# A change to a kernel

A Trainium2 kernel in Tile. Each change is traced through the code before it is run; then its result is given, and at the end why.

## The inputs

From the reference program:

~~~python
D_MODEL = 1024
BATCH = 1
SEQ = 512
DEPTH = 1
HEAD_DIM = 64
N_HEADS_DSA = 8
N_HEADS_MOBA = 8
N_IDX_HEADS = 4
IDX_DIM = 64
DSA_TOPK = 256
MOBA_BLOCK = 256
MOBA_TOPK = 3
N_BUCKETS = 32
MAX_DISTANCE = 128
D_FF = 2816
Q_BLOCK = 128
MOBA_Q_CHUNK = 32
EPS = 1e-6
W_DSA = N_HEADS_DSA * HEAD_DIM
W_MOBA = N_HEADS_MOBA * HEAD_DIM
W_IDX_Q = N_IDX_HEADS * IDX_DIM
SPLIT_SIZES = (W_DSA, W_DSA, W_DSA, W_MOBA, W_MOBA, W_MOBA, W_IDX_Q, IDX_DIM, N_IDX_HEADS, 2 * D_MODEL)
SPLIT_POINTS = tuple(int(v) for v in np.cumsum(SPLIT_SIZES)[:-1])
D_IN = int(sum(SPLIT_SIZES))
kernel_name = 'hybrid_dsa_moba_gated_macaron'
_drawn_inputs = setup_inputs
def setup_inputs(seed: int = 0) -> dict:
    key = jax.random.key(seed)
    ks = jax.random.split(key, 20)
    f32 = jnp.float32
    L = DEPTH
    def dense(k, shape):
        return jax.random.normal(k, shape, f32) * (shape[-2] ** -0.5)
    def gain(k, shape):
        return 1.0 + 0.02 * jax.random.normal(k, shape, f32)
    return {
        'x': jax.random.normal(ks[0], (BATCH, SEQ, D_MODEL), f32),
        'ffn1_norm': gain(ks[1], (L, D_MODEL)),
        'ffn1_w_gu': dense(ks[2], (L, D_MODEL, 2 * D_FF)),
        'ffn1_w_down': dense(ks[3], (L, D_FF, D_MODEL)),
        'mix_norm': gain(ks[4], (L, D_MODEL)),
        'w_in': dense(ks[5], (L, D_MODEL, D_IN)),
        'b_gate': 0.1 * jax.random.normal(ks[6], (L, 2 * D_MODEL), f32),
        'q_norm_dsa': gain(ks[7], (L, HEAD_DIM)),
        'k_norm_dsa': gain(ks[8], (L, HEAD_DIM)),
        'q_norm_moba': gain(ks[9], (L, HEAD_DIM)),
        'k_norm_moba': gain(ks[10], (L, HEAD_DIM)),
        'w_branch_dsa': dense(ks[11], (L, W_DSA, D_MODEL)),
        'w_branch_moba': dense(ks[12], (L, W_MOBA, D_MODEL)),
        'w_out': dense(ks[13], (L, D_MODEL, D_MODEL)),
        'ffn2_norm': gain(ks[14], (L, D_MODEL)),
        'ffn2_w_gu': dense(ks[15], (L, D_MODEL, 2 * D_FF)),
        'ffn2_w_down': dense(ks[16], (L, D_FF, D_MODEL)),
        'rel_bias': 0.1 * jax.random.normal(ks[17], (N_BUCKETS, N_HEADS_DSA + N_HEADS_MOBA), f32),
    }
def setup_inputs(seed=0):
    import zlib
    import numpy as np
    out = dict(_drawn_inputs(seed))
    spreads = {}
    factors = {'ffn1_norm': 4.873,
     'mix_norm': 5.413,
     'b_gate': 8.0,
     'q_norm_dsa': 8.0,
     'k_norm_dsa': 8.0,
     'q_norm_moba': 8.0,
     'k_norm_moba': 8.0,
     'ffn2_norm': 7.302,
     'rel_bias': 5.91}
    for name, (base, spread) in spreads.items():
        noise = np.random.default_rng([zlib.crc32(name.encode()), seed]).standard_normal(out[name].shape)
        drawn = base * np.exp(spread * noise) if base else spread * noise
        out[name] = __import__('jax').numpy.asarray(drawn.astype(out[name].dtype))
    for name, factor in factors.items():
        out[name] = (out[name] * factor).astype(out[name].dtype)
    return out
~~~

## The kernel

This version passes the check below.

~~~python
import math
from contextlib import ExitStack
import numpy as np
import concourse.bass as bass
import concourse.tile as tile
from concourse import mybir
from concourse._compat import with_exitstack
from concourse.masks import make_identity
F32 = mybir.dt.float32
F32R = mybir.dt.float32r
AF = mybir.ActivationFunctionType
ALU = mybir.AluOpType
P = 128
S = 512
D = 1024
F = 2816
DH = 64
NB = 32
TOPK = 128
EPS = 1e-6
BIG = 1e30
NQ = S // P
KD = D // P
NF = F // P
TMPS, RAWS = 9, 2
AHEAD_A, AHEAD_B, GATES, GATES_B = 14, 14, 7, 3
PIN = (0, 20, 28, 31)
LAG = 11
SPIN = 10
HURRY = 200
EVERY = 2
C_QA, C_KA, C_VA, C_QB, C_KB, C_VB, C_QI, C_KI, C_G = 0, 512, 1024, 1536, 2048, 2560, 3072, 3328, 3396
U_QA, U_KA, U_QB, U_KB, U_QI, U_KI, U_G = 0, 4, 8, 12, 16, 18, 19
NOSYNC = mybir.DependencyInfo(mybir.DependencyClass.NoSync, mybir.DependencyReason.DATA)
def f32(ap):
    return ap.bitcast(F32)
@with_exitstack
def block_kernel(ctx, tc, x, gains, wgu1, wd1, w_in, w_v, wb_a, wb_b, w_out, wgu2, wd2, rel_bias, onehot, out):
    nc = tc.nc
    def pool(name, bufs=1, **kw):
        return ctx.enter_context(tc.tile_pool(name=name, bufs=bufs, **kw))
    cp = pool("const")
    sb = pool("sb")
    ps = pool("ps", space=bass.MemoryType.PSUM)
    dr = pool("dr", space=bass.MemoryType.DRAM)
    uid = [0]
    group = {"kind": None, "ops": [], "load": None}
    def table_op(kind, *a, **k):
        def after(prior, make):
            op = make()
            for x in prior:
                tc.add_manual_dep(op.ins, x.ins.name, NOSYNC, reason="table set")
            return op
        if group["kind"] != kind:
            prior, group["kind"], group["ops"], group["load"] = group["ops"][-16:], kind, [], None
            group["load"] = after(prior, lambda: nc.scalar.preload_act_table_set(kind))
        op = after([group["load"]], lambda: nc.scalar.activation(*a, **k))
        group["ops"].append(op)
        return op
    def sigmoid(*a, **k):
        table_op("sigmoid_and_others", *a, AF.Sigmoid, **k)
    def log_exp(out, src, fn, **k):
        table_op("natural_log_exp_and_others", out, src, fn, **k)
    ctx.enter_context(tc.manual_schedule(engines={mybir.EngineType.PE}))
    def T(tag, bufs, shape=(P, S), dt=F32, p=sb):
        uid[0] += 1
        return p.tile(list(shape), dt, tag=tag, name=f"{tag}{uid[0]}", bufs=bufs)
    def tmp(dt=F32):
        return T("tmp", TMPS, (P, S), dt)
    def mmps():
        return T("mm", 3, p=ps)
    def sps():
        return T("s", 2, p=ps)
    def tps():
        return T("pt", 2, p=ps)
    def wtiles(n):
        return (T(t, b, (P, 1024), dt)[:, 0:n] for t, b, dt in (("raw", RAWS, F32), ("whi", 3, F32R), ("wlo", 3, F32R)))
    def wsplit(raw, hi, lo, eng=nc.gpsimd):
        nc.scalar.activation(hi, raw, AF.Copy)
        eng.tensor_sub(lo, raw, f32(hi))
    def wunit(src):
        raw, hi, lo = wtiles(src.shape[1])
        nc.sync.dma_start(raw, src)
        wsplit(raw, hi, lo)
        return tuple(a.rearrange("p (k c) -> p k c", c=P) for a in (hi, lo))
    def mm3(pt, wh, wl, xh, xl, start, stop):
        nc.tensor.matmul(pt, wh, xh, start=start, stop=False)
        nc.tensor.matmul(pt, wh, xl, start=False, stop=False)
        nc.tensor.matmul(pt, wl, xh, start=False, stop=stop)
    def run(gen):
        for _ in gen:
            pass
    def together(gens):
        for _ in zip(*gens):
            pass
        for g in gens:
            run(g)
    def mmk(pt, w, xs):
        wh, wl = w
        n = wh.shape[1]
        for k in range(n):
            mm3(pt, wh[:, k, :], wl[:, k, :], xs[k][0], xs[k][1], k == 0, k == n - 1)
            yield
    def pair_a():
        return T("a", 16, (P, S), F32R), T("a", 16, (P, S), F32R)
    def split(dst, src):
        hi, lo = dst
        nc.scalar.activation(hi, src, AF.Copy)
        nc.vector.tensor_sub(lo, src, f32(hi))
        return dst
    HALF = (slice(0, DH), slice(DH, P))
    ident = cp.tile([P, P], F32, name="ident")
    make_identity(nc, ident)
    onesd = cp.tile([P, P], F32, name="onesd")
    nc.gpsimd.memset(onesd, 1.0 / D)
    bd = cp.tile([P, P], F32R, name="bd")
    nc.gpsimd.memset(f32(bd), 0.0)
    nc.gpsimd.memset(f32(bd)[0:DH, 0:DH], 1.0 / DH)
    nc.gpsimd.memset(f32(bd)[DH:P, DH:P], 1.0 / DH)
    idle = tmp()[:, 0:P]
    nc.vector.memset(idle, 0.0)
    warm = T("o", 1, p=ps)
    for _ in range(SPIN):
        nc.tensor.matmul(warm[:, 0:P], idle, idle, start=True, stop=True)
    G_N1, G_MIX, G_N2, G_BG, G_QA, G_KA, G_QB, G_KB = 0, 8, 16, 24, 40, 41, 42, 43
    gT = cp.tile([P, 44], F32, name="gT")
    nc.scalar.dma_start(gT, gains)
    epst = cp.tile([P, 1], F32, name="epst")
    nc.gpsimd.memset(epst, EPS)
    gqk = cp.tile([P, 4], F32, name="gqk")
    for i, f in enumerate((0.0625, -0.5, 0.0625, -0.5)):
        nc.gpsimd.tensor_scalar(gqk[:, i:i + 1], gT[:, G_QA + i:G_QA + i + 1], f, None, op0=ALU.mult)
    def blocks(a):
        return a.rearrange("p (t c) -> p t c", c=P)
    def rev(a):
        o = a[:, P - 1:P]
        return bass.AP(o.tensor, o.offset, [list(o.ap[0]), [P, NQ], [-1, P]])
    def gcol(i):
        return gT[:, i:i + 1]
    h = [cp.tile([P, S], F32, name=f"h{c}") for c in range(KD)]
    def scaled(c, g0, src):
        xh = T("x", 16, (P, S), F32R)
        xl = T("x", 16, (P, S), F32R)
        g = gcol(g0 + c)
        nc.scalar.activation(xh, src, AF.Copy, scale=g)
        nc.vector.scalar_tensor_tensor(xl, src, g, f32(xh), op0=ALU.mult, op1=ALU.subtract)
        return xh, xl
    def squares(c, ssum):
        if c == 0:
            nc.scalar.activation(ssum, h[c], AF.Square)
        else:
            sq = tmp()
            nc.scalar.activation(sq, h[c], AF.Square)
            nc.vector.tensor_add(ssum, ssum, sq)
    def norm_tile(c, g0, ssum):
        x2 = scaled(c, g0, h[c])
        squares(c, ssum)
        return x2
    def rsqrt_parts(v):
        y, b = tmp(), tmp()
        log_exp(y, v, AF.Ln, bias=epst)
        log_exp(y, y, AF.Exp, scale=-0.5)
        nc.scalar.activation(b, y, AF.Square)
        nc.vector.scalar_tensor_tensor(b, v, EPS, b, op0=ALU.add, op1=ALU.mult)
        return y, b
    def norm_r(ssum):
        p = tps()
        nc.tensor.matmul(p, onesd, ssum, start=True, stop=True)
        y, b = rsqrt_parts(p)
        r = T("R", 1)
        nc.vector.tensor_scalar(y, y, -0.5, None, op0=ALU.mult)
        nc.vector.scalar_tensor_tensor(r, b, -3.0, y, op0=ALU.add, op1=ALU.mult)
        return r
    PARTS = ((0, 8), (8, 8), (16, 6))
    whole, halves = (slice(0, S),), (slice(0, S // 2), slice(S // 2, S))
    def ffn(xs, wgu, wd, after, lead, halves=whole):
        tiles = []
        begun = [0]
        def start():
            f = begun[0]
            if f < NF:
                begun[0] += 1
                for pt, u in ((mmps(), f), (sps(), NF + f)):
                    tiles.append((pt, mmk(pt, wunit(wgu[u]), xs)))
        r = lead(tiles, start, begun)
        for f0, nf in PARTS:
            acts = []
            for f in range(f0, f0 + nf):
                if begun[0] <= f:
                    start()
                if f in hooks:
                    hooks.pop(f)()
                (pg, gg), (pu, gu) = tiles.pop(0), tiles.pop(0)
                run(gg)
                run(gu)
                g1, s, u1 = tmp(), tmp(), tmp()
                nc.vector.tensor_mul(g1, pg, r)
                sigmoid(s, g1)
                nc.vector.tensor_mul(u1, pu, r)
                nc.vector.tensor_mul(g1, g1, s)
                nc.vector.tensor_mul(u1, g1, u1)
                acts.append(split(pair_a(), u1))
            last = f0 + nf == NF
            for c in range(KD):
                w = wunit(wd[c][:, f0 * P:(f0 + nf) * P])
                for b in halves if last and c == KD - 1 else whole:
                    pd = mmps()[:, b]
                    run(mmk(pd, w, [[a[:, b] for a in x] for x in acts]))
                    nc.vector.scalar_tensor_tensor(h[c][:, b], pd, 0.5, h[c][:, b], op0=ALU.mult, op1=ALU.add)
                    if last:
                        after(c, b)
    xs1 = []
    ss1 = T("os", 1)
    def lead1(tiles, start, begun):
        ws = []
        for k in range(KD):
            nc.sync.dma_start(h[k], x[k * P:(k + 1) * P, :])
            if k % 2 == 0:
                pieces = [a.rearrange("p (k u c) -> p k u c", k=2, c=P) for a in wtiles(1024)]
            raw, hi, lo = (a[:, k % 2] for a in pieces)
            for i in range(2):
                nc.sync.dma_start(raw[:, 2 * i:2 * i + 2],
                                  wgu1[i * NF:i * NF + 2, :, k * P:(k + 1) * P].rearrange("u p c -> p u c"))
            ws.append((raw, hi, lo))
        pts = [f() for f in (mmps, mmps, sps, sps)]
        for k, (raw, hi, lo) in enumerate(ws):
            wsplit(raw, hi, lo, nc.vector)
            xs1.append(scaled(k, G_N1, h[k]))
            squares(k, ss1)
            if k == KD - 1:
                r = norm_r(ss1)
            for u, pt in enumerate(pts):
                mm3(pt, hi[:, u], lo[:, u], *xs1[k], k == 0, k == KD - 1)
        for u in (0, 2, 1, 3):
            tiles.append((pts[u], ()))
        begun[0] = 2
        start()
        return r
    tab = cp.tile([NB + 1, 16], F32, name="tab")
    nc.gpsimd.memset(tab, BIG)
    fd = dr.tile([16, 640], F32, name="fd")
    ohs = []
    def load_tables():
        nc.sync.dma_start(tab[0:NB, :], rel_bias)
        for i in range(2):
            ohs.append(tmp()[0:NB + 1, 0:320])
            nc.sync.dma_start(ohs[i], onehot[:, i * 320:(i + 1) * 320])
        nc.scalar.activation(tab[0:NB, :], tab[0:NB, :], AF.Copy, scale=-1.0)
    def make_tables():
        for i in range(2):
            p = tps()
            nc.tensor.matmul(p[0:16, 0:320], tab, ohs[i], start=True, stop=True)
            frev = tmp()[0:16, 0:320]
            nc.vector.tensor_copy(frev, p[0:16, 0:320])
            nc.sync.dma_start(fd[:, i * 320:(i + 1) * 320], frev)
    hooks = {4: load_tables, 6: make_tables}
    def bias_tile(hd):
        t = T("bias", 2)
        f0 = fd[hd:hd + 1, 0:S]
        nc.sync.dma_start(t, bass.AP(f0.tensor, f0.offset, [[1, P], [1, S]]))
        return t
    us = []
    ss2 = T("os", 1)
    ffn(xs1, wgu1, wd1, lambda c, b: us.append(norm_tile(c, G_MIX, ss2)), lead1)
    steps = [0]
    late = []
    def later(n, fn):
        late.append((steps[0] + n, fn))
    def tick():
        steps[0] += 1
        for x in [x for x in late if x[0] <= steps[0]]:
            late.remove(x)
            x[1]()
    def flush():
        while late:
            late.pop(0)[1]()
    def unit(src, xs, post):
        p = mmps()
        for _ in mmk(p, wunit(src), xs):
            tick()
            yield
        post(p)
    def proj(u, post):
        return unit(w_in[u], us, post)
    def ki_post(p):
        kx = tmp()
        nc.vector.tensor_mul(kx, p, r2)
        for b in HALF:
            nc.scalar.activation(ki[0][b, :], kx[0:DH, :], AF.Copy)
        for b in HALF:
            nc.vector.tensor_sub(ki[1][b, :], kx[0:DH, :], f32(ki[0])[0:DH, :])
        wx = tmp()
        nc.scalar.activation(blocks(wx)[DH:DH + 4], rev(kx)[DH:DH + 4], AF.Copy, scale=0.5)
        def tok():
            p = tps()
            for t in range(NQ):
                nc.tensor.transpose(p[:, t * 4:(t + 1) * 4], wx[DH:DH + 4, t * P:(t + 1) * P],
                                    ident[DH:DH + 4, DH:DH + 4])
            nc.vector.tensor_copy(wtok.rearrange("p t c -> p (t c)"), p[:, 0:16])
        later(9, tok)
    def qi_post(p):
        qx = tmp()
        nc.vector.tensor_mul(blocks(qx), rev(p), rev(r2))
        for e, b in enumerate(HALF):
            q = T("a", 16, (P, S), F32R)
            nc.scalar.activation(q[b, :], qx[b, :], AF.Copy)
            nc.vector.tensor_sub(q[HALF[1 - e], :], qx[b, :], f32(q)[b, :])
            qi.append(q)
    def qk_post(p, gain, isq, dst):
        q1 = tmp()
        nc.vector.tensor_mul(q1, p, r2)
        sq = tmp()
        sh, sl = tmp(F32R), tmp(F32R)
        nc.scalar.activation(sh, q1, AF.Square)
        nc.gpsimd.tensor_mul(sq, q1, q1)
        nc.gpsimd.tensor_sub(sl, sq, f32(sh))
        def norm():
            p2 = mmps()
            nc.tensor.matmul(p2, bd, sh, start=True, stop=False)
            nc.tensor.matmul(p2, bd, sl, start=False, stop=True)
            y, b = rsqrt_parts(p2)
            nc.vector.scalar_tensor_tensor(b, b, -3.0, y, op0=ALU.add, op1=ALU.mult)
            t = T("q" if isq else "k", 2, (P, 2, S), F32R)
            if isq:
                nc.vector.tensor_mul(blocks(y), rev(q1), rev(b))
                low = t
            else:
                nc.vector.tensor_mul(y, q1, b)
                low = T("kl", 2, (P, S), F32R)
            for e, h1 in enumerate(HALF):
                h2 = HALF[1 - e]
                g = gain[h1]
                nc.scalar.activation(t[h1, e, :], y[h1, :], AF.Copy, scale=g)
                if not isq:
                    nc.scalar.activation(t[h2, e, :], y[h1, :], AF.Copy, scale=g)
                nc.vector.scalar_tensor_tensor(t[h2, e, :] if isq else low[h1, :], y[h1, :], g, f32(t)[h1, e, :],
                                               op0=ALU.mult, op1=ALU.subtract)
            dst.extend([t] if isq else [t, low])
        later(LAG, norm)
    def v_units(br, j, dsts, bank=mmps):
        vs = []
        def post(t, p):
            for e, v in enumerate(vs):
                src = p[:, e * P:(e + 1) * P].rearrange("p (e d) -> p e d", e=2)
                nc.scalar.activation(v[:, t, :, 0, :], src, AF.Copy, scale=r2T[:, t:t + 1])
                nc.vector.scalar_tensor_tensor(v[:, t, :, 1, :], src, r2T[:, t:t + 1], f32(v)[:, t, :, 0, :],
                                               op0=ALU.mult, op1=ALU.subtract)
        ws = [wunit(w_v[4 * br + 2 * j + i]) for i in range(2)]
        wh, wl = ([a.rearrange("p k c -> p (k c)").rearrange("p (k c) -> p k c", k=4)[:, k] for a in w for k in range(4)]
                  for w in zip(*ws))
        for t in range(NQ):
            if t % 2 == 0:
                p = bank()
            o = p[:, (t % 2) * 256:(t % 2 + 1) * 256]
            b = slice(t * P, (t + 1) * P)
            for k in range(KD):
                mm3(o, us[k][0][:, b], us[k][1][:, b], wh[k], wl[k], k == 0, k == KD - 1)
                if k % 2:
                    tick()
                    yield
            if t == 1:
                vs.extend(T("v", 3, (P, NQ, 2, 2, DH), F32R) for _ in dsts)
                for v, dst in zip(vs, dsts):
                    dst.append(v.rearrange("p t e s d -> p t e (s d)"))
            if t % 2:
                post(t - 1, p[:, 0:256])
                post(t, o)
    def qk_units(br, pr, q, k):
        u = (U_QA, U_QB)[br] + pr
        g = 2 * br
        return [proj(u, lambda p: qk_post(p, gqk[:, g:g + 1], True, q)),
                proj(u + 4, lambda p: qk_post(p, gqk[:, g + 1:g + 2], False, k))]
    ki = [T("a", 16, (P, S), F32R) for _ in range(2)]
    qi = []
    wtok = cp.tile([P, NQ, 4], F32, name="wtok")
    WOFF = (0, 0, 256, 640)
    work = cp.tile([P, 1152], F32, name="work")
    def score(qt, hd):
        W = P * (qt + 1)
        acc = work[:, WOFF[qt]:WOFF[qt] + W]
        b = HALF[hd % 2]
        q = qi[hd][:, qt * P:(qt + 1) * P]
        p = sps()
        nc.tensor.matmul(p[:, 0:W], q, ki[0][:, 0:W], start=True, stop=False)
        nc.tensor.matmul(p[:, 0:W], q[b], ki[1][b, 0:W], start=False, stop=True)
        rl = tmp()
        with tc.high_priority(HURRY):
            nc.scalar.activation(rl[:, 0:W], p[:, 0:W], AF.Relu, scale=0.125)
        wc = wtok[:, qt, hd:hd + 1]
        if hd == 0:
            nc.vector.tensor_scalar(acc, rl[:, 0:W], wc, None, op0=ALU.mult)
        else:
            nc.vector.scalar_tensor_tensor(acc, rl[:, 0:W], wc, acc, op0=ALU.mult, op1=ALU.add)
        if hd == 3:
            dg = acc[:, qt * P:W]
            nc.gpsimd.affine_select(out=dg, in_=dg, pattern=[[-1, P]], compare_op=ALU.is_ge, fill=-3e38,
                                    base=P - 1, channel_multiplier=-1)
    def topk(qt):
        W = P * (qt + 1)
        acc = work[:, WOFF[qt]:WOFF[qt] + W]
        for i in range(TOPK // 8):
            m8 = T("m8", 4, (P, 8))
            op = nc.vector.max(out=m8, in_=acc)
            if i == 0:
                tc.add_manual_dep(op.ins, sums[PIN[qt]].ins.name, NOSYNC, reason="after the attention's own steps")
            nc.vector.match_replace(out=acc, in_to_replace=m8, in_values=acc, imm_value=-2e38)
        nc.vector.tensor_scalar(acc, acc, -2e38, BIG, op0=ALU.not_equal, op1=ALU.mult)
    PTW = 1664
    pts = [[cp.tile([P, PTW], F32R, name=f"pt{i}{j}") for j in range(2)] for i in range(2)]
    for i in range(2):
        for j in range(2):
            nc.gpsimd.memset(f32(pts[i][j])[:, 1408:1536], 0.0)
    sums = {}
    def attention(br, pairs, outs, extra):
        sel = br == 0
        bias, prob, tms, osum = {}, {}, {}, {}
        def table(hd):
            if hd < 8:
                bias[hd] = bias_tile(br * 8 + hd)
        def rows(qt):
            return T(f"l{qt}", 1, (P, P * (qt + 1)))
        def masks(i):
            if sel and i < 32 and i % 4:
                hd, qt = divmod(i, 4)
                W = P * (qt + 1)
                tms[i] = rows(qt)
                nc.gpsimd.tensor_add(tms[i], bias[hd][:, S - W:S], work[:, WOFF[qt]:WOFF[qt] + W])
        def logits(i):
            if i >= 32:
                return
            hd, qt = divmod(i, 4)
            if qt == 0:
                table(hd + 1)
            e = hd % 2
            b = HALF[e]
            (q,), (k, kl), _ = pairs[hd // 2]
            W = P * (qt + 1)
            N = max(W, 256)
            p = sps()
            qb = q[:, e, qt * P:(qt + 1) * P]
            nc.tensor.matmul(p[:, 0:N], qb, k[:, e, 0:N], start=True, stop=False)
            nc.tensor.matmul(p[:, 0:N], qb[b], kl[b, 0:N], start=False, stop=True)
            masks(i + 1)
            pe = tms.pop(i) if i in tms else rows(qt)
            st = T("st", 8, (P, 4))
            with tc.high_priority(HURRY):
                sums[i] = nc.vector.tensor_tensor_reduce(
                    out=pe, in0=p[:, 0:W], in1=pe if sel and qt else bias[hd][:, S - W:S],
                    scale=1.0, scalar=3e38, op0=ALU.add, op1=ALU.min, accum_out=st[:, 0:1])
                log_exp(pe, pe, AF.Exp, bias=st[:, 0:1], scale=-1.0, accum_out=st[:, 1:2])
                nc.vector.reciprocal(st[:, 2:3], st[:, 1:2])
                nc.vector.tensor_scalar(pe, pe, st[:, 2:3], None, op0=ALU.mult)
            prob[i] = pe
        def turn(i):
            hd, qt = divmod(i, 4)
            pe = prob.pop(i)
            pp = tps()
            for kt in range(qt + 1):
                nc.tensor.transpose(pp[:, kt * P:(kt + 1) * P], pe[:, kt * P:(kt + 1) * P], ident)
            def dst(a):
                o = a[:, qt * P + P - 1:qt * P + P]
                return bass.AP(o.tensor, o.offset, [list(o.ap[0]), [384, qt + 1], [-1, P]])
            src = pp[:, 0:(qt + 1) * P].rearrange("p (k c) -> p k c", c=P)
            pth, ptl = pts[hd % 2]
            nc.scalar.activation(dst(pth), src, AF.Copy)
            nc.vector.tensor_sub(dst(ptl), src, dst(f32(pth)))
        def values(hd):
            e = hd % 2
            v = pairs[hd // 2][2][0]
            pth, ptl = pts[hd % 2]
            po = T("o", 1, p=ps)
            for kt in range(NQ):
                q0 = min(kt, 2) * P
                c = 384 * kt + q0
                nc.tensor.matmul(po[:, q0:S], v[:, kt, e, :], pth[:, c:c + S - q0], start=kt == 0, stop=False)
                nc.tensor.matmul(po[:, q0:S], v[:, kt, e, :], ptl[:, c:c + S - q0], start=False, stop=kt == NQ - 1)
            if e == 0:
                osum[0] = T("os", 1)
            ot = tmp()
            with tc.high_priority(HURRY):
                nc.scalar.activation(ot[0:DH, :], po[DH:P, :], AF.Copy)
                nc.vector.tensor_add(osum[0][e * DH:(e + 1) * DH, :], po[0:DH, :], ot[0:DH, :])
            if e == 1:
                outs.append(split(pair_a(), osum[0]))
        table(0)
        logits(0)
        yield 2
        logits(1)
        yield 1
        for i in range(32):
            logits(i + 2)
            yield 1
            turn(i)
            yield 1
            if i % 4 == 1 and i > 4:
                values(i // 4 - 1)
            if extra and i % EVERY == 0:
                extra.pop(0)()
            yield 1
        yield 3
        values(7)
    def weave(att, filler, ahead):
        for _ in range(ahead):
            next(filler, None)
        for n in att:
            for _ in range(n):
                next(filler, None)
    def chain(units):
        for u in units:
            yield from u
    open_q = {}
    def gate(gi, keep):
        def post(p):
            if gi in (3, 4):
                g1 = T("kl", 2)
            elif gi in (5, 6) and gi < GATES:
                g1 = open_q.setdefault(0, T("q", 2, (P, 2, S)) if gi == 5 else None)[:, gi - 5, :]
            else:
                g1 = tmp()
            nc.vector.tensor_mul(g1, p, r2)
            keep[gi] = g1
        return proj(U_G + gi, post)
    def branch(wb, c, o, post):
        return unit(wb[c], o, post)
    def opened(gi):
        g1 = gates.pop(gi)
        sigmoid(g1, g1, bias=gcol(G_BG + gi))
        return g1
    moba, dsa = ([([], [], []) for _ in range(4)] for _ in range(2))
    def qk(br, pr):
        return qk_units(br, pr, *(dsa, moba)[br][pr][0:2])
    def vv(br, j, **kw):
        return v_units(br, j, [a[2] for a in (dsa, moba)[br][2 * j:2 * j + 2]], **kw)
    ps3 = [mmps() for _ in range(2)]
    together([mmk(p, wunit(w_in[U_QB + 4 * i]), us) for i, p in enumerate(ps3)])
    v0 = vv(1, 0, bank=sps)
    next(v0)
    r2 = norm_r(ss2)
    for _ in range(6):
        next(v0)
    p = tps()
    for t in range(NQ):
        nc.tensor.transpose(p[:, t:t + 1], r2[0:1, t * P:(t + 1) * P], ident[0:1, 0:1])
    r2T = cp.tile([P, NQ], F32, name="r2T")
    nc.vector.tensor_copy(r2T, p[:, 0:NQ])
    qk_post(ps3[0], gqk[:, 2:3], True, moba[0][0])
    qk_post(ps3[1], gqk[:, 3:4], False, moba[0][1])
    run(v0)
    for u, post in ((U_KI, ki_post), (U_QI, qi_post), (U_QI + 1, qi_post)):
        run(proj(u, post))
    ob, oa = [], []
    extra = [lambda qt=qt, hd=hd: score(qt, hd) for qt in range(1, NQ) for hd in range(4)]
    gates = {}
    fill = chain(qk(1, 1) + qk(1, 2) + [vv(1, 1)] + qk(1, 3) + [gate(KD + c, gates) for c in range(GATES_B)]
                 + qk(0, 0) + [vv(0, 0)])
    weave(attention(1, moba, ob, extra), fill, AHEAD_B)
    run(fill)
    for qt in range(1, NQ):
        topk(qt)
    mixb = [T("a", 16) for _ in range(KD)]
    for c in range(KD):
        if c + GATES_B < KD:
            run(gate(KD + c + GATES_B, gates))
        g1 = opened(KD + c)
        run(branch(wb_b, c, ob, lambda p: nc.vector.tensor_mul(mixb[c], p, g1)))
    fill = chain(qk(0, 1) + qk(0, 2) + [vv(0, 1)] + qk(0, 3) + [gate(c, gates) for c in range(GATES)])
    weave(attention(0, dsa, oa, []), fill, AHEAD_A)
    run(fill)
    flush()
    mixed = []
    for c in range(KD):
        if c + GATES < KD:
            run(gate(c + GATES, gates))
        g1 = opened(c)
        ma = tmp()
        run(branch(wb_a, c, oa, lambda p: nc.vector.tensor_mul(ma, p, g1)))
        nc.vector.tensor_add(ma, ma, mixb[c])
        if c < 3:
            m = T("kqk"[c], 2, (P, 2, S), F32R)
            dst = m[:, 0, :], m[:, 1, :]
        else:
            dst = pair_a()
        mixed.append(split(dst, ma))
    ss3 = T("os", 1)
    xs2 = []
    def wout_post(c, p):
        nc.vector.tensor_add(h[c], p, h[c])
        xs2.append(norm_tile(c, G_N2, ss3))
    ps2 = [mmps() for _ in range(2)]
    together([mmk(p, wunit(w_out[c]), mixed) for c, p in enumerate(ps2)])
    for c, p in enumerate(ps2):
        wout_post(c, p)
    for c in range(2, KD):
        run(unit(w_out[c], mixed, lambda p: wout_post(c, p)))
    def lead2(tiles, start, begun):
        start()
        together([t[1] for t in tiles])
        start()
        next(tiles[2][1])
        return norm_r(ss3)
    def emit(c, b):
        nc.sync.dma_start(out[c * P:(c + 1) * P, b], h[c][:, b])
    ffn(xs2, wgu2, wd2, emit, lead2, halves)
def _onehot():
    i = np.arange(640)
    d = 511 - i
    df = np.maximum(d, 1).astype(np.float32)
    large = 16 + (np.log(df / np.float32(16)) / np.float32(math.log(8)) * np.float32(16)).astype(np.int32)
    b = np.where(d < 16, d, np.minimum(large, NB - 1))
    b = np.where(d < 0, NB, b)
    return (np.arange(NB + 1)[:, None] == b[None, :]).astype(np.float32)
def _units(w, cols=None, n=P):
    cols = range(0, w.shape[1], n) if cols is None else cols
    return np.stack([w[:, c:c + n].reshape(-1, P, n).transpose(1, 0, 2).reshape(P, -1) for c in cols])
def kernel(**inputs):
    import concourse.bacc as bacc
    from concourse.bass_utils import run_bass_kernel_spmd
    nc = bacc.Bacc("TRN2", target_bir_lowering=False, num_devices=1)
    arrays, args = {}, []
    def add(name, a):
        a = np.ascontiguousarray(a)
        arrays[f"in_{name}_dram"] = a
        args.append(nc.dram_tensor(f"in_{name}_dram", a.shape, mybir.dt.from_np(a.dtype), kind="ExternalInput").ap())
    w = {n: np.asarray(a)[0] for n, a in inputs.items() if n != "rel_bias"}
    gains = [w[n].reshape(-1, P) for n in ("ffn1_norm", "mix_norm", "ffn2_norm", "b_gate")]
    gains += [np.tile(w[n], 2)[None] for n in ("q_norm_dsa", "k_norm_dsa", "q_norm_moba", "k_norm_moba")]
    add("x", w["x"].T)
    add("gains", np.concatenate(gains).T)
    add("ffn1_w_gu", _units(w["ffn1_w_gu"]))
    add("ffn1_w_down", _units(w["ffn1_w_down"]))
    add("w_in", _units(w["w_in"], [c + P * i for c, n in ((C_QA, 4), (C_KA, 4), (C_QB, 4), (C_KB, 4), (C_QI, 2),
                                                          (C_KI, 1), (C_G, 16)) for i in range(n)]))
    add("w_v", np.concatenate([_units(w["w_in"][r:r + S], [c], 256) for c0 in (C_VA, C_VB) for c in (c0, c0 + 256)
                               for r in (0, S)]))
    for name in ("w_branch_dsa", "w_branch_moba", "w_out", "ffn2_w_gu", "ffn2_w_down"):
        add(name, _units(w[name]))
    add("rel_bias", inputs["rel_bias"])
    add("onehot", _onehot())
    o = nc.dram_tensor("out_0_dram", (D, S), F32, kind="ExternalOutput").ap()
    with tile.TileContext(nc) as tc:
        block_kernel(tc, *args, o)
    r = run_bass_kernel_spmd(nc, [arrays], core_ids=[0])
    return np.ascontiguousarray(r.results[0]["out_0_dram"].T)[None]
~~~

## The check

Each version is built for the chip and then run in the instruction-level simulator with its race detector on. The run must end, and the outputs must be finite and agree with the reference within bounds. A version can fail by a data race, a semaphore race, a deadlock, NaN or inf, wrong values, a read of memory that it has not written, or a refusal by the build. The simulator fills memory that was never written with NaN and refuses most reads of bytes that still belong to an earlier tile. Tile gives a tile its slot at its first write; tiles of one tag take their slots in the order in which the code first writes them, while other ready work may be reordered; a deadlock over slots is found when the kernel is built. The race detector takes semaphore waits and drains, with what follows from them, as order. Queue order serves between TensorE's matmuls and transposes, except in the row-tile case below; on another engine it does not order a compute instruction's write after an earlier compute instruction's read, whatever the distance. It also counts as data races, when nothing orders them, two engines on one PSUM bank and 32-partition quadrant, reads included; two matmuls from different row tiles of one tiling mode into one bank and quadrant; and two Pool instructions in which different Q7 cores both read or both write the same 16 partitions, the cores being counted from each operand's start partition. A wait on an engine's compute instruction covers its earlier compute instructions. Most reads of SBUF or PSUM bytes last written under another tensor's name are refused, padding included.

## Change 1, to the kernel above

~~~diff
--- before.py
+++ after.py
@@ -22,7 +22,7 @@
 NQ = S // P
 KD = D // P
 NF = F // P
-TMPS, RAWS = 9, 2
+TMPS, RAWS = 7, 3
 AHEAD_A, AHEAD_B, GATES, GATES_B = 14, 14, 7, 3
 PIN = (0, 20, 28, 31)
 LAG = 11
@@ -111,8 +111,6 @@
     HALF = (slice(0, DH), slice(DH, P))
     ident = cp.tile([P, P], F32, name="ident")
     make_identity(nc, ident)
-    onesd = cp.tile([P, P], F32, name="onesd")
-    nc.gpsimd.memset(onesd, 1.0 / D)
     bd = cp.tile([P, P], F32R, name="bd")
     nc.gpsimd.memset(f32(bd), 0.0)
     nc.gpsimd.memset(f32(bd)[0:DH, 0:DH], 1.0 / DH)
@@ -164,8 +162,9 @@
         nc.vector.scalar_tensor_tensor(b, v, EPS, b, op0=ALU.add, op1=ALU.mult)
         return y, b
     def norm_r(ssum):
-        p = tps()
-        nc.tensor.matmul(p, onesd, ssum, start=True, stop=True)
+        p, ones = tps(), tmp()[:, 0:P]
+        nc.gpsimd.memset(ones, 1.0 / D)
+        nc.tensor.matmul(p, ones, ssum, start=True, stop=True)
         y, b = rsqrt_parts(p)
         r = T("R", 1)
         nc.vector.tensor_scalar(y, y, -0.5, None, op0=ALU.mult)
@@ -285,12 +284,12 @@
     def ki_post(p):
         kx = tmp()
         nc.vector.tensor_mul(kx, p, r2)
+        wx = tmp()
+        nc.scalar.activation(blocks(wx)[DH:DH + 4], rev(kx)[DH:DH + 4], AF.Copy, scale=0.5)
         for b in HALF:
             nc.scalar.activation(ki[0][b, :], kx[0:DH, :], AF.Copy)
         for b in HALF:
             nc.vector.tensor_sub(ki[1][b, :], kx[0:DH, :], f32(ki[0])[0:DH, :])
-        wx = tmp()
-        nc.scalar.activation(blocks(wx)[DH:DH + 4], rev(kx)[DH:DH + 4], AF.Copy, scale=0.5)
         def tok():
             p = tps()
             for t in range(NQ):
~~~

### Trace

1. The diff, hunk by hunk.
 - `TMPS, RAWS = 9, 2` becomes `7, 3`: SBUF tags `tmp` (2 KiB slots) and `raw` (4 KiB slots).
 - The const tile `onesd` and its Pool memset go.
 - `norm_r` takes `ones` as a [128,128] slice of a `tmp`, memset on Pool, read by one matmul into tag `pt`.
 - `ki_post` writes `wx` (tag `tmp`) before the `ki` writes instead of after.

2. Space per partition: `tmp` loses 2 × 2048 = 4096 B, `raw` gains 4096 B, `onesd` returns 512 B. The total falls by 512 B, so space is not an issue.

3. Does `ones` have its bytes before the matmul reads it? `nc.gpsimd.memset(ones, 1.0 / D)` writes all 128 columns that `nc.tensor.matmul(p, ones, ssum, ...)` reads, under the same tile name, in F32, into SBUF, which Pool may write. Tile orders the pair. The value is 1/1024, as before. The slot is released after the matmul, before `rsqrt_parts` needs its `y` and `b`. This closes for all three calls.

4. Does the moved `wx` read anything unready? It reads `rev(kx)[DH:DH + 4]`, written by `nc.vector.tensor_mul(kx, p, r2)` just before. `tok` transposes rows 64..67 of `wx`, all 512 columns of which are written. `kx` still has its later readers and stays live until they finish. Values are unchanged.

5. `raw` at 3 slots: each tile goes through `wsplit` and is then free. `lead1` makes four pieces of `raw`; the fourth needs the first released, and the first is read by `wsplit(raw, hi, lo, nc.vector)` for k = 0 and 1, which does not need the fourth piece. `whi` and `wlo` keep 3 slots. No cycle appears.

6. Now `tmp` at 7 slots. `ffn` takes three per f (`g1, s, u1`); with the two `ohs` tiles held between hooks 4 and 6 that is 5. `qk_post` first-writes in the order `q1`, `sh`, `sq`, `sl`. `sq` goes once `sl` is written; `sh` and `sl` go at `norm`'s matmuls; `q1` goes only after `norm` has written `y` and `b`. `norm` runs LAG = 11 ticks later, and a unit gives 8 ticks. So the K post at T+8 comes before the Q norm at T+11, and tag order is q1a, sha, sqa, sla, q1b, shb, sqb, slb, ya, ba, with short-lived `rl` or `ot` tiles possibly between.

7. Without other holders: after the Q post 3 remain, and the K post raises that to 3 + 4 = 7. This fits exactly. At norm a, `sha` and `sla` go, then `y` and `b` come: 6 live. The first fill units therefore pass.

8. Are there holders elsewhere? The fill chain of the MoBA attention is `... qk(1, 3) + [gate(KD + c, gates) for c in range(GATES_B)] + qk(0, 0) + [vv(0, 0)]`. For gi = 8, 9, 10 `post` takes the last branch, `g1 = tmp()`, and `keep[gi] = g1`. Those three tiles are read again only in `opened(KD + c)` and the `wb_b` branch post, after `run(fill)` and after the qk(0,0) matmuls in PE's manual order.

9. qk(0,0) by hand with 7 slots. Gates: 3. Q post: q1a 4, sha 5, sqa 6, sla 7; sqa leaves, 6. K post: q1b 7; `shb` has no slot. Can PE reach norm a without it? Its matmuls lie two more ticks on, need only `sha` and `sla`, and a `mm` bank whose reader `q1a` is already placed. So `sha` and `sla` leave: 5 live (three gates, q1a, q1b). `shb` makes 6, `sqb` makes 7. `slb` needs an eighth.

10. Which of the seven could leave? `sqb` is read by the very instruction that writes `slb`. `shb` is read by that too and by norm b. `q1b` waits for norm b. `q1a` waits for `nc.vector.tensor_mul(blocks(y), rev(q1), rev(b))`, whose `ya` and `ba` come after `slb` in tag order. The gates wait for branch matmuls that PE issues after norm b's `nc.tensor.matmul(p2, bd, sl, ...)`, which needs `slb`. The circle is closed.

11. The same count against 9 slots: `slb` is the eighth, `sqb` leaves, `ya` and `ba` make 9. The old constant fits exactly, so the model agrees with the passing code.

12. Weighing: memory contents and arithmetic are sound in every hunk, but the slot cycle at qk(0,0) does not depend on the schedule, because tag order and PE order are both fixed. The forecast is a deadlock over `tmp` slots, found at build.

Verdict before the run: it deadlocks (chance of passing: 4 in 100).

### Result

The version deadlocked.

~~~text
DeadlockException: Deadlock detected!
Tile whi894_4700 (needed by I-4703, InstActivation from kernel.py::79) is waiting for a slot of tag 'whi' of pool 'sb' (bufs=3); all of that tag's slots are held by whi803_4299, whi806_4305, whi889_4665.
Tile raw906_4773 (needed by I-4776, InstDMACopy from kernel.py::83) is waiting for a slot of tag 'raw' of pool 'sb' (bufs=3); all of that tag's slots are held by raw893_4699, raw897_4719, raw902_4753.
Tile bias984_5172 (needed by I-5173, InstDMACopy from kernel.py::259) is waiting for a slot of tag 'bias' of pool 'sb' (bufs=2); all of that tag's slots are held by bias956_5061, bias957_5063.
Tile tmp801_4294 (needed by I-4297, InstTensorTensor from kernel.py::315) is waiting for a slot of tag 'tmp' of pool 'sb' (bufs=7); all of that tag's slots are held by tmp713_3927, tmp738_4029, tmp758_4122, tmp779_4213, tmp798_4290, tmp799_4292, tmp800_4293.
Tile l1986_5177 (needed by I-5178, InstTensorTensor from kernel.py::426) is waiting for a slot of tag 'l1' of pool 'sb' (bufs=1); all of that tag's slots are held by l1959_5068.
Tile l2999_5218 (needed by I-5219, InstTensorTensor from kernel.py::426) is waiting for a slot of tag 'l2' of pool 'sb' (bufs=1); all of that tag's slots are held by l2963_5086.
Tile l31008_5263 (needed by I-5264, InstTensorTensor from kernel.py::426) is waiting for a slot of tag 'l3' of pool 'sb' (bufs=1); all of that tag's slots are held by l3974_5114.
If the tiles on a line above must be live at the same time, raise bufs= for their tag or give some of them another tag.
  line 639, in kernel: with tile.TileContext(nc) as tc:
~~~

## Trying a fix

Steps 8 to 10 found this fault. The held `tmp713`, `tmp738` and `tmp758` are the three gates, `tmp779` is `q1a`, and `tmp798`, `tmp799` and `tmp800` are `q1b`, `sqb` and `shb`. `tmp801`, waiting at line 315, is `slb`. The repair must end `qk(0, 0)` before the gates take slots.

~~~diff
--- before.py
+++ after.py
@@ -551,6 +551,6 @@
     extra = [lambda qt=qt, hd=hd: score(qt, hd) for qt in range(1, NQ) for hd in range(4)]
     gates = {}
-    fill = chain(qk(1, 1) + qk(1, 2) + [vv(1, 1)] + qk(1, 3) + [gate(KD + c, gates) for c in range(GATES_B)]
-                 + qk(0, 0) + [vv(0, 0)])
+    fill = chain(qk(1, 1) + qk(1, 2) + [vv(1, 1)] + qk(1, 3) + qk(0, 0) + [vv(0, 0)]
+                 + [gate(KD + c, gates) for c in range(GATES_B)])
     weave(attention(1, moba, ob, extra), fill, AHEAD_B)
     run(fill)
~~~

The 16 ticks of `vv(0, 0)` cover `LAG`, so the last norm ends before the first gate; `qk(0, 0)` then peaks at seven. The risk is its move 24 ticks earlier: its `q` tile comes at tick 83, after `logits(23)` at 80, and its second `v` at 88 waits for `values(5)` near 94. Both repeat the offsets of `qk(1, 2)` and `vv(1, 1)` 48 ticks before. Space is unchanged. Short-lived `rl` and `ot` tiles remain the doubt; a pass is likely. Chance of passing: 86 in 100.

The patched version passed the check.

The run confirms that with the gates last in the fill chain the version builds and passes; it was not run on a chip. It does not show the forecast's tick numbers. The patch cures the slot cycle and keeps `TMPS, RAWS = 7, 3` and the other hunks, none of which was run alone. It gives up the gates' earlier place in the chain. The DSA chain already has its gates last, and the version passed with that chain unchanged. The word "must" in the try is too strong: the deadlock message also offers more slots for the tag, or another tag for some of the tiles.

## Why change 1 failed

The deciding rule is in the stated check: a tile gets its slot at its first write, in code order within a tag, so tiles held until later TensorE work cannot make room for a write which that work waits for. Before the change nine `tmp` slots protected these lines: with three gates parked they still left six for the two posts and the first `norm`.

On a chip. The build stops while the instructions are being ordered, so no program exists and nothing reaches a chip.

The trace in hindsight. The forecast was right, and steps 8 to 10 decided it.

Step 9 is false in "two more ticks on": the K post comes at T+8 and `norm` at T+11, so three. The conclusion stands.

Step 11's nine counts `ya` and `ba` both live beside the rest. No printed run had eight slots with the gates in their old place, so "fits exactly" is a peak count and not a proven minimum.

Step 6 allows for "short-lived" `rl` or `ot` tiles in between. None of the seven holders was such a tile.

To carry over. When a change lowers the slot count of a shared tag, add the tiles parked across a later phase to those of the deferred steps, and ask at each first write whether any holder can leave before that write happens.
